# A change to a kernel

A Trainium2 kernel in raw Bass. Each change is traced through the code before it is run; then its result is given, and at the end why.

## The inputs

From the reference program:

~~~python
D_MODEL = 1024
BATCH = 1
SEQ = 256
DEPTH = 2
GRID_W = 64
CTX_LEN = 256
EPS = 1e-6
ROPE_THETA = 10000.0
Q_BLOCK = 128
FOURIER_WIDTH = D_MODEL // 4
FOURIER_GROUPS = 4
FOURIER_GROUP_DIM = FOURIER_WIDTH // FOURIER_GROUPS
DIFF_WIDTH = D_MODEL - FOURIER_WIDTH
DIFF_HEAD_DIM = 64
DIFF_V_DIM = 2 * DIFF_HEAD_DIM
DIFF_HEADS = DIFF_WIDTH // DIFF_V_DIM
IN_WIDTH_EVEN = 3 * DIFF_WIDTH + FOURIER_WIDTH
ATTN_SCALE = DIFF_HEAD_DIM ** -0.5
LAMBDA_STD = 0.1
CONV_WIDTH = 31
D_FF = -(-8 * D_MODEL // (3 * 256)) * 256
N_A_LAYERS = DEPTH // 2
N_B_LAYERS = DEPTH - N_A_LAYERS
D_RNN = D_MODEL
RG_HEADS = 4
RG_BLOCK = D_RNN // RG_HEADS
CONV_W = 4
RG_C = 8.0
HEAD_DIM = 128
N_HEADS = D_MODEL // HEAD_DIM
D_ATT = N_HEADS * HEAD_DIM
MOBA_BLOCK = 256
MOBA_TOPK = 3
Q_CHUNK = 16
NEG_INF = -1e30
_drawn_inputs = setup_inputs
def setup_inputs(seed=0):
    out = dict(first_inputs(seed))
    for name, value in second_inputs(seed + 1).items():
        if name != "x":
            out[name + "_2"] = value
    return out
def setup_inputs(seed=0):
    import zlib
    import numpy as np
    out = dict(_drawn_inputs(seed))
    spreads = {}
    factors = {'ev_lambda_q2': 8.0,
     'od_pw1_b': 8.0,
     'od_dw_b': 6.042,
     'od_ln_g': 3.55,
     'od_ln_b': 7.726,
     'od_pw2_b': 5.187,
     'norm_g_2': 5.685,
     'rg_conv_b_2': 7.574,
     'rg_b_a_2': 8.0,
     'rg_b_x_2': 8.0,
     'kv_norm_g_2': 8.0,
     'kv_mod_b_2': 8.0,
     'final_norm_g_2': 2.795}
    for name, (base, spread) in spreads.items():
        noise = np.random.default_rng([zlib.crc32(name.encode()), seed]).standard_normal(out[name].shape)
        drawn = base * np.exp(spread * noise) if base else spread * noise
        out[name] = jnp.asarray(drawn.astype(out[name].dtype))
    for name, factor in factors.items():
        out[name] = (out[name] * factor).astype(out[name].dtype)
    return out
~~~

## The kernel

This version passes the check below. Parts that the changes do not touch are left out, as marked.

~~~python
from contextlib import ExitStack
import concourse.bass as bass
from concourse import mybir
F32 = mybir.dt.float32
R32 = mybir.dt.float32r
BF16 = mybir.dt.bfloat16
ALU = mybir.AluOpType
ACT = mybir.ActivationFunctionType
AX_X = mybir.AxisListType.X
P = 128
D = 1024
KT = D // P
S = 256
NT = S // P
EPS = 1e-6
D_FF = 2816
DIFF_W = 768
HEADS = DIFF_W // P
KEYS = 2 * S
SUB_SCALE = 1.0 - 0.2
# ... lines 21 to 104 left out
def build(nc, t_in, out):
    with ExitStack() as ctx:
        sems = {}
        def sem(name):
            if name not in sems:
                sems[name] = ctx.enter_context(nc.semaphore(name))
            return sems[name]
        def seen(kind, stage, n):
            return sem(kind), STEPS_BEFORE[kind, stage] + n
# ... lines 114 to 118 left out
        w_hi = [place(f"w_hi{i}", [P, UNIT], (48 + 8 * i) * KB, R32) for i in range(N_SPLIT)]
# ... lines 120 to 123 left out
        xT_hi = place("xT_hi", [P, KT, S], 164 * KB, R32)
        xT_lo = place("xT_lo", [P, KT, S], 172 * KB, R32)
        x = place("x", [P, NT, D], 180 * KB)
        S1 = 188 * KB
        xn = place("xn", [P, NT, D], S1)
# ... lines 129 to 139 left out
        ident = small("ident", [P, P])
# ... lines 141 to 146 left out
        four_g = small("four_g", [P, 2, 2, P])
# ... lines 148 to 152 left out
        a_col = small("a_col", [P, KT])
        b_col = small("b_col", [P, KT])
        ss = small("ss", [P, 12])
        ms = small("ms", [P, 12])
        rstd = small("rstd", [P, 12])
# ... lines 158 to 196 left out
        o_tok = place("o_tok", [P, NT, DIFF_W], S1)
        o_full = place("o_full", [P, HEADS, S], BIG + 40 * KB)
        dft = place("dft", [P, NT, 512], 196 * KB)
        ftT = place("ftT", [P, 2, 512], BIG)
# ... lines 201 to 251 left out
        bank = [ctx.enter_context(nc.psum_tensor(f"bank{i}", [P, 512], F32)) for i in range(8)]
# ... lines 253 to 257 left out
        s_hi, s_lo, s_used = sem("w_hi"), sem("w_lo"), sem("w_used")
# ... lines 259 to 262 left out
        def pc(name, k=0, n=1):
            return pcol[:, COL[name] + k:COL[name] + k + n]
# ... lines 265 to 268 left out
        def _(sp):
# ... lines 270 to 296 left out
            ada = t_in["ada_w"]
# ... lines 298 to 345 left out
            for t in range(NT):
                sp.wait_ge(sem("result"), t + 1)
                sp.dma_start(out[0, t * P:(t + 1) * P, :], xn[:, t, :]).then_inc(sem("stored"), 16)
            sp.wait_ge(sem("stored"), 16 * NT)
        @block.gpsimd
        def _(pool):
# ... lines 352 to 355 left out
            pool.memset(eps_col[:, :], EPS).then_inc(sem("filled"), 1)
            pool.wait_ge(sem("filled"), 3)
            def pow_half(stage, n):
                pool.wait_ge(*seen("ms", stage, 1))
                pool.tensor_tensor(rstd[:, 0:n], ms[:, 0:n], neg_half[:, 0:n], ALU.pow).then_inc(sem("rstd"), 1)
            def pow_heads(part, a, b):
                pool.wait_ge(*seen("ms", "sub", part))
                pool.tensor_tensor(rstd[:, a:b], ms[:, a:b], neg_half[:, a:b], ALU.pow).then_inc(sem("rstd"), 1)
            def pow_tiles(stage):
                for t in range(NT):
                    pool.wait_ge(*seen("ms", stage, t + 1))
                    pool.tensor_tensor(rstd[:, t:t + 1], ms[:, t:t + 1], neg_half[:, t:t + 1], ALU.pow).then_inc(sem("rstd"), 1)
            def load_job(q, w, col, units=range(4), i=None):
                for j in units:
                    a = 4 * q + j
                    if a >= N_ALAND:
                        pool.wait_ge(s_step, at(2 * (a - N_ALAND) + 2, i, 8))
                    pool.dma_start(a_land[j % 2][:, :].rearrange("p (k n) -> p k n", k=2),
                                   kview(w)[:, 2 * j:2 * j + 2, bass.ds(col, D)]).then_inc(a_landed[j % 2], 16)
            def load_bias(q, src):
                for g in range(4):
                    pool.dma_start(row_bias[q][32 * g:32 * g + 32, :],
                                   src[:, 256 * g:256 * g + 256].broadcast_to([32, 256])).then_inc(sem("row_bias_in"), 16)
# ... lines 379 to 392 left out
            def load_gate(name, dst):
                pool.wait_ge(sem("gate_out"), gate_stored("pw2b" if name == "pw2" else name))
                pool.dma_start(dst[:, :], gate_dram[name][0:1, :].broadcast_to([P, D])).then_inc(sem("gate_in"), 16)
            ada_b, mod_b = t_in["ada_b"], t_in["mod_b_2"]
            ada = [t_in["ada_w"][n] for n in range(2)]
# ... lines 398 to 400 left out
            for q in range(3):
                load_job(q, ada[0], (q + 2) * D, range(2))
# ... lines 403 to 405 left out
                load_job(q, ada[0], (q + 2) * D, range(2, 4))
            pool.wait_ge(sem("turn"), 12)
            load_bias(0, ada_b[0:1, 2 * D:3 * D])
            gate_rows(0)
# ... lines 410 to 421 stand in the diff
            load_bias("pw2b", t_in["od_pw2_b"])
            def load_row(name, dst, landed_sem):
                src = t_in[name]
                if len(src.shape) == 1:
                    src = src.rearrange("(a n) -> a n", a=1)
                pool.dma_start(dst[:, :], src[0:1, :].broadcast_to([P, D])).then_inc(sem(landed_sem), 16)
            def zero_ffn():
                pool.memset(zeros[:, :], 0.0).then_inc(sem("zeros"), 1)
            pow_tiles("n_ffn0")
            load_job(4, ada[1], 0, range(2))
            zero_ffn()
            pool.wait_ge(*seen("lo", "sub", HEADS))
            pool.wait_ge(sem("four_y"), 1)
# ... lines 435 to 437 left out
            for h in range(2):
                for c in range(4):
                    pool.dma_start(pw1_bias[:, c, 256 * h:256 * h + 256],
                                   t_in["od_pw1_b"][0:1, D * h + 256 * c:D * h + 256 * c + 256].broadcast_to([P, 256])).then_inc(sem("conv_in"), 16)
# ... lines 442 to 456 left out
            pool.wait_ge(*seen("ss", "n_pw1", 2 * NT))
            pool.dma_start(waves[:, :, :], t_in["k_waves"].rearrange("(t p) n -> p t n", p=P)).then_inc(sem("conv_in"), 16)
            pool.dma_start(back[:, :, :], t_in["k_back"].rearrange("c p n -> p c n")).then_inc(sem("conv_in"), 16)
            pool.wait_ge(*seen("lo", "n_pw1", NT * KT))
# ... lines 461 to 488 left out
            pool.tensor_tensor(rstd[:, 4:4 + NT], ms[:, 4:4 + NT], neg_half[:, 0:NT], ALU.pow).then_inc(sem("rstd"), 1)
# ... lines 490 to 512 left out
        def _(act):
            def split_hi(u, i=None):
# ... lines 515 to 518 left out
                if u >= N_SPLIT:
                    act.wait_ge(s_used, at(u - N_SPLIT + 1, i, 6))
                act.activation(w_hi[u % N_SPLIT][:, :], w_land[n % N_LAND][:, :], ACT.Copy).then_inc(s_hi, 1)
            def job_copy(q, i=None):
# ... lines 523 to 527 left out
                elif q == 3:
                    act.wait_ge(sem("gate_out"), gate_stored("out"))
                src = JOB_ROWS.get(q, COLS)
                if i is not None:
                    act.activation(kept_rows[:, bass.ds(i * 256, 256)], COLS[:, 256:512], ACT.Copy).then_inc(sem("rows_kept"), 1)
                act.activation(job_rows[:, :], src[:, 256:512], ACT.Copy).then_inc(s_rows, 1)
            def norm_square(stage, src, junk):
                for t in range(NT):
                    act.activation(junk[:, t, :], src[:, t, :], ACT.Square,
                                   accum_out=ss[:, t:t + 1]).then_inc(sem("ss"), 1)
            def half_squares(stage, residual_steps, ns=range(2 * NT), tiles_first=False):
                for n in ns:
                    t, c = (n // 2, n % 2) if tiles_first else (n % 2, n // 2)
                    act.wait_ge(sem("xres"), residual_steps + n + 1)
                    if n >= 2:
                        act.wait_ge(*seen("ss", stage, n - 1))
                    if n >= 2 and stage == "n_rg":
# ... lines 545 to 553 stand in the diff
                act.wait_ge(landed[n % N_LAND], 32 * (n // N_LAND + 1))
                act.wait_ge(s_used, u - N_SPLIT + 1)
                for h, done in ((0, sem("w_hi_half")), (1, s_hi)):
                    cols = slice(UNIT // 2 * h, UNIT // 2 * h + UNIT // 2)
                    act.activation(w_hi[u % N_SPLIT][:, cols], w_land[n % N_LAND][:, cols], ACT.Copy).then_inc(done, 1)
            def tile_hi(stage, full, hi, shift, banks, unit, residual_steps=None):
                def upper(t, k):
                    cols = slice(t * P, t * P + P)
                    act.wait_ge(*seen("tr", stage, KT * t + 8))
                    act.activation(full[:, k, cols], bank[banks[t][1]][:, P * (k - 4):P * (k - 4) + P], ACT.Identity,
                                   scale=a_col[:, k:k + 1], bias=mc(shift, k, 1)).then_inc(sem("act_full"), 1)
                for t in range(NT):
# ... lines 566 to 568 left out
                    for k in range(KT):
                        if (t, k) == (0, 4) and residual_steps is not None:
                            half_squares(stage, residual_steps, (3,))
                        act.wait_ge(*(seen("full", stage, 4 * t + k + 1) if k < 4 else seen("act_full", stage, 4 * t + k - 3)))
                        act.activation(hi[:, k, cols], full[:, k, cols], ACT.Copy).then_inc(sem("hi"), 1)
# ... lines 574 to 584 left out
            def load_rows(g):
                r = 0
                for name, n in ROW_GROUPS[g]:
                    if name in ("mod_b_2_0", "mod_b_2_1"):
                        layer = int(name[-1])
# ... lines 590 to 595 left out
            act.dma_start(ident[:, :], t_in["k_ident"]).then_inc(sem("ident_in"), 16)
# ... lines 597 to 612 left out
            for n, name in enumerate(("ev_lambda_q1", "ev_lambda_k1", "ev_lambda_q2", "ev_lambda_k2")):
                act.dma_start(lam_in[:, n, :], t_in[name][0:1, :].broadcast_to([P, 64])).then_inc(sem("consts_in"), 16)
# ... lines 615 to 629 left out
            def turns(c):
# ... lines 631 to 637 left out
            for c in range(5):
# ... lines 639 to 644 left out
                if c == 0:
                    act.wait_ge(sem("ctx_in"), 16)
                    act.wait_ge(*seen("rstd", "n_x", 1))
                    norm_square("n_ctx", ctx_x, ctx_junk)
                if c == 1:
                    act.wait_ge(sem("four_gmm"), 1)
                    act.activation(four_g[:, :, :, :].rearrange("p c f n -> p (c f n)"), bank[2][:, :], ACT.Copy).then_inc(sem("four_gs"), 1)
# ... lines 652 to 654 left out
                if c == 1:
                    act.wait_ge(*seen("lo", "n_ctx", KT))
# ... lines 657 to 662 left out
                if c == 2:
                    act.wait_ge(s_used, 6)
                    for t in range(NT):
                        act.activation(k_ctx[:, t, :], bank[2 + t][:, :], ACT.Copy).then_inc(sem("in_act"), 1)
                if c == 3:
                    act.wait_ge(s_used, 8)
# ... lines 669 to 672 left out
            ITS = [(h, t) for h in range(HEADS) for t in range(NT)]
            def exps(n):
                for c in range(2):
# ... lines 676 to 678 left out
                    act.activation(prob[:, n % 2, c, :], bank[2 * (n % 2) + c][:, :], ACT.Exp, scale=0.125,
                                   bias=nb[:, n % 2, c:c + 1], accum_out=esum[:, n % 2, c:c + 1]).then_inc(sem("d_exp"), 1)
            def head_out(n):
                h, t = ITS[n]
                act.wait_ge(sem("d_pv"), n + 1)
                o = o_tok[:, t, h * P:h * P + P]
                act.activation(o, bank[o_bank(n)][:, 0:P], ACT.Copy, scale=rsum[:, n % 2, 0:1]).then_inc(sem("d_o"), 1)
                if n >= 2:
                    act.wait_ge(*seen("ss", "sub", n - 1))
                act.wait_ge(sem("d_o"), n + 1)
                act.activation(sq_junk[:, n % 2, :], o, ACT.Square,
                               accum_out=ss[:, n:n + 1]).then_inc(sem("ss"), 1)
            def spectrum_rows(f):
                act.wait_ge(sem("four_ft"), f + 1)
                act.activation(ftT[:, f, :], bank[f][:, :], ACT.Copy).then_inc(sem("four_fts"), 1)
            def late_values(src):
                act.wait_ge(*((s_used, 10) if src == 0 else (sem("in_ctx"), 1)))
                for t in range(NT):
                    act.activation(v_tok[:, (NT if src == 0 else 0) + t, 256:768], bank[6 + t][:, :], ACT.Copy).then_inc(sem("in_act"), 1)
            act.wait_ge(sem("in_ctx"), 1)
            exps(0)
            late_values(1)
# ... lines 701 to 721 stand in the diff
            def dense_out(stage, after, residual_steps):
                split_hi(BASE[stage] + 2)
                split_hi(BASE[stage] + 3)
                split_hi(BASE[stage] + 4)
                half_squares(after, residual_steps, (0, 1, 2))
# ... lines 727 to 730 left out
            dense_out("out", "n_ffn0", 0)
# ... lines 732 to 735 left out
            def ffn(layer, loops, first_job):
                base = BASE[f"ffn{layer}"]
                off = layer * FCH
                tile_hi(f"n_ffn{layer}", xfull, xT_hi, 6 * layer + 3, AFTER_DENSE, base + 2, 8 * layer)
                def silu(c, u, i=None):
                    act.wait_ge(s_used, at(u + 2, i, 6))
# ... lines 742 to 793 left out
            for n in range(NT * KT):
                k, cols = n % KT, slice(n // KT * P, n // KT * P + P)
                act.wait_ge(sem("ln_norm"), n + 1)
                act.activation(xfull[:, k, cols], csq[:, k, cols], ACT.Silu, scale=pc("od_ln_g", k),
                               bias=pc("od_ln_b", k)).then_inc(sem("full"), 1)
                act.wait_ge(*seen("full", "ln", n + 1))
                act.activation(xT_hi[:, k, cols], xfull[:, k, cols], ACT.Copy).then_inc(sem("hi"), 1)
# ... lines 801 to 804 left out
            def rg_rows(c):
                act.wait_ge(s_used, base + 2 * c + 2)
# ... lines 807 to 862 left out
            act.wait_ge(s_used, base + 7)
# ... lines 864 to 867 left out
            for k in range(4, KT):
                act.wait_ge(*seen("full", "rg", k + 1))
                act.activation(xT_hi[:, k, :], y_full[:, k, :], ACT.Copy).then_inc(sem("hi"), 1)
            dense_out("rg_out", "n_kv", 16)
            tile_hi("n_kv", kv_full, xT_hi, V_KV, AFTER_DENSE, BASE["kv"] + 2, 16)
            def copies(stage, c, dst):
# ... lines 874 to 878 left out
                act.wait_ge(s_used, BASE[stage] + 2 * c + 2)
# ... lines 880 to 910 left out
            def gate_rows(c):
                act.wait_ge(s_used, base + 2 * c + 2)
# ... lines 913 to 935 left out
            for c in range(2):
                for t in range(NT):
                    part = ag[:, t, 512 * c:512 * c + 512]
                    act.activation(part, part, ACT.Silu).then_inc(sem("ag_silu"), 1)
            for k in range(KT):
                act.wait_ge(*seen("tr", "ao", 4 * (k // 2) + 4))
                act.activation(xT_hi[:, k, :], bank[4 + k // 2][:, 256 * (k % 2):256 * (k % 2) + 256], ACT.Copy).then_inc(sem("hi"), 1)
                act.wait_ge(*seen("lo", "ao", k + 1))
            dense_out("att_out", "n_last", 20)
        @block.vector
        def _(dve):
            count = [0]
            def link(ins):
                count[0] += 1
                ins.then_inc(sem("dve_chain"), 1)
                dve.wait_ge(sem("dve_chain"), count[0])
# ... lines 952 to 958 left out
            def job_units(q, units, i=None, es=range(2)):
                c = 0 if JOBS[q] < V_MOD0 else 2
                for j in units:
                    dve.wait_ge(a_landed[j % 2], at(16 * (2 * q + j // 2 + 1), i, 32))
                    for e in es:
                        n = 2 * j + e
                        w = a_land[j % 2][:, e * D:e * D + D]
                        if n == 0:
                            if q >= 1:
                                dve.wait_ge(s_sums, at(q, i, 1))
                            ins = dve.tensor_scalar(job_sum[:, :], w, silu_c[:, c, n:n + 1], None, ALU.mult)
                        else:
                            dve.wait_ge(s_step, at(8 * q + n, i, 8))
                            ins = dve.scalar_tensor_tensor(out=job_sum[:, :], in0=w, scalar=silu_c[:, c, n:n + 1],
                                                           in1=job_sum[:, :], op0=ALU.mult, op1=ALU.add)
                        ins.then_inc(s_step, 1)
            def job_cols(q, i=None):
                v = JOBS[q]
                dve.wait_ge(*((s_sums, q + 1) if q < 3 else (s_red, at(turned_upto(q), i, 1))))
                if i is None:
# ... lines 979 to 988 left out
            def norm_stats(stage, src, dst, n=NT, width=D):
                dve.wait_ge(*seen("ss", stage, n))
                dve.tensor_scalar(ms[:, 0:n], ss[:, 0:n], 1.0 / width, EPS, ALU.mult, ALU.add).then_inc(sem("ms"), 1)
                dve.wait_ge(*seen("rstd", stage, 1))
                if dst is not None:
                    for t in range(NT):
# ... lines 995 to 1005 stand in the diff
                    if not whole and k % 2 == 0:
                        dve.wait_ge(*seen("tr", stage, 2 * k + 4))
                    src = banks[k // 2][:, 256 * (k % 2):256 * (k % 2) + 256]
                    if b is None:
                        ins = dve.tensor_scalar(full[:, k, :], src, a(k), None, ALU.mult)
                    else:
                        ins = dve.tensor_scalar(full[:, k, :], src, a(k), b(k), ALU.mult, ALU.add)
                    ins.then_inc(sem("full"), 1)
                    if n >= 1:
                        low(n - 1)
                low(len(ks) - 1)
            parts_done = [0]
            def residual(c, t, b, wait):
                cols = slice(512 * c, 512 * c + 512)
                part = tmp[:, parts_done[0] % 2, :]
                parts_done[0] += 1
                dve.wait_ge(*wait)
                link(dve.tensor_tensor(part, bank[b][:, :], gate[:, cols], ALU.mult))
                dve.tensor_tensor(x[:, t, cols], x[:, t, cols], part, ALU.add).then_inc(sem("xres"), 1)
            def tile_mean(stage, t, squares):
                dve.wait_ge(*seen("ss", stage, squares))
                mean_sq = ms[:, t:t + 1]
                if stage == "n_rg":
# ... lines 1029 to 1037 left out
                    dve.scalar_tensor_tensor(out=mean_sq, in0=ms[:, 4 + t:5 + t], scalar=EPS, in1=ss[:, 9 + 2 * t:10 + 2 * t],
                                             op0=ALU.mult, op1=ALU.add).then_inc(sem("ms"), 1)
                else:
                    link(dve.tensor_tensor(mean_sq, ss[:, 2 * t:2 * t + 1], ss[:, 2 * t + 1:2 * t + 2], ALU.add))
                    dve.tensor_scalar(mean_sq, mean_sq, 1.0 / D, EPS, ALU.mult, ALU.add).then_inc(sem("ms"), 1)
            def tile_normed(stage, t):
                dve.wait_ge(*seen("rstd", stage, t + 1))
                dve.tensor_scalar(xn[:, t, :], x[:, t, :], rstd[:, t:t + 1], None, ALU.mult).then_inc(sem("xn"), 1)
# ... lines 1046 to 1053 left out
            def tile_operand(stage, full, hi, lo, shift, banks, between, unit, squares=2 * NT):
                def low(n):
                    t, k = n // KT, n % KT
                    cols = slice(t * P, t * P + P)
                    dve.wait_ge(*seen("hi", stage, n + 1))
                    dve.tensor_tensor(lo[:, k, cols], full[:, k, cols], hi[:, k, cols].bitcast(F32),
                                      ALU.subtract).then_inc(sem("lo"), 1)
                for n in range(NT * KT):
# ... lines 1062 to 1071 left out
                    if k < 4:
                        if k == 0:
                            dve.wait_ge(*seen("tr", stage, n + 4))
                        dve.tensor_scalar(full[:, k, t * P:t * P + P], bank[banks[t][0]][:, P * k:P * k + P],
                                          a_col[:, k:k + 1], mc(shift, k, 1), ALU.mult, ALU.add).then_inc(sem("full"), 1)
# ... lines 1077 to 1134 left out
            ITS = [(h, t) for h in range(HEADS) for t in range(NT)]
            def row_max(n):
                b = n % 2
                if n >= 2:
                    dve.wait_ge(sem("d_exp"), 2 * (n - 1))
# ... lines 1140 to 1158 left out
            plan = [((s_used, 2), 0, 512, 0), ((s_used, 4), 2, 256, 2), ((sem("in_lat"), 1), 0, 512, 4),
# ... lines 1160 to 1179 left out
            full_lo("n_ctx", ctx_full, ctxT_hi, ctxT_lo, bank[4:8], lambda k: b_col[:, k:k + 1],
                    lambda k: mcol_ctx[:, k:k + 1], whole=True)
            split_lo(5)
            take(1)
            job_units(0, range(1))
            split_lo(6)
            take(2)
            job_units(0, (1,))
            split_lo(7)
            job_units(0, (2,))
            split_lo(8)
            job_units(0, (3,))
            job_units(1, (0,))
            softplus_lambda()
            take(3)
            job_units(1, (1,))
            split_lo(9)
# ... lines 1197 to 1202 stand in the diff
                    row_max(n + 1)
                if n == 0:
                    job_units(2, (0, 1))
                dve.wait_ge(sem("d_exp"), 2 * n + 2)
                if n >= 2:
                    dve.wait_ge(sem("d_o"), n - 1)
                link(dve.reciprocal(rsum[:, b, :], esum[:, b, :]))
                link(dve.tensor_scalar(rsum[:, b, 1:2], rsum[:, b, 1:2], esum[:, b, 0:1], lam_tmp[:, 5:6], ALU.mult, ALU.mult))
# ... lines 1211 to 1213 left out
                                         in1=prob[:, b, 0, :], op0=ALU.mult, op1=ALU.add).then_inc(sem("d_diff"), 1)
                if n == 0:
                    split_lo(10)
                if n in (1, 2):
# ... lines 1218 to 1240 stand in the diff
                                  xT_hi[:, HEADS + f, :].bitcast(F32), ALU.subtract).then_inc(sem("four_lo"), 1)
# ... lines 1242 to 1249 stand in the diff
                    dve.wait_ge(sem("x_bias"), 2 * NT)
                residual(0, 0, 0, seen("part", stage, 1))
                residual(0, 1, 1, (s_used, BASE[stage] + 2))
                split_lo(BASE[stage] + 4)
                residual(1, 0, 2, seen("part", stage, 2))
# ... lines 1255 to 1260 left out
                return [(1, 1, 3, (s_used, BASE[stage] + 4))]
            mod_cols(pc("ffn_norm_g", 0, KT), 4)
            left = dense_residual("out", "n_ffn0")
            def ffn(layer, loops, first_job, left):
                base = BASE[f"ffn{layer}"]
                off = layer * FCH
                tile_operand(f"n_ffn{layer}", xfull, xT_hi, xT_lo, 6 * layer + 3, AFTER_DENSE, left, base + 2)
                def hidden(c, i=None):
                    for t in range(NT):
                        dve.wait_ge(sem("silu_g"), at(2 * (off + c) + t + 1, i, 4))
                        dve.tensor_tensor(hid[:, t, :], silu_g[:, t, :], bank[t][:, 256:512], ALU.mult).then_inc(sem("hid"), 1)
                def hidden_lo(c, i=None):
                    dve.wait_ge(sem("hT_hi"), at(off + c + 1, i, 2))
                    dve.tensor_tensor(hT_lo[:, :, :].rearrange("p k s -> p (k s)"), bank[6][:, :],
# ... lines 1275 to 1282 stand in the diff
                def pair(done, q, i, following=True):
                    for b in range(2):
                        u = base + 2 + 6 * done + 3 * b
                        c = 1 + 2 * done + b
                        split_lo(u + 2, i)
                        split_lo(u + 3, i)
                        hidden(c, i)
                        if b == 1 - layer:
                            split_lo(u + 4, i)
                            if following:
                                job_units(q + 1, (0,), i)
                            hidden_lo(c, i)
                            job_cols(q, i)
                            if following:
                                job_units(q + 1, (1,), i)
                        else:
                            job_units(q + layer, (2,), i)
# ... lines 1300 to 1333 left out
            def glu(c):
                dve.wait_ge(s_used, BASE["pw1"] + 2 * c + 2)
# ... lines 1336 to 1417 left out
            def ln_low(n):
                k, cols = n % KT, slice(n // KT * P, n // KT * P + P)
                dve.wait_ge(*seen("hi", "ln", n + 1))
                dve.tensor_tensor(xT_lo[:, k, cols], xfull[:, k, cols], xT_hi[:, k, cols].bitcast(F32),
                                  ALU.subtract).then_inc(sem("lo"), 1)
# ... lines 1423 to 1436 left out
            dve.tensor_scalar(half_bias[:, :], pc("rg_b_x_2", 0, KT), 0.5, None, ALU.mult).then_inc(sem("half_bias"), 1)
# ... lines 1438 to 1482 left out
                                  ALU.subtract).then_inc(sem("lo"), 1)
# ... lines 1484 to 1495 left out
                    dve.tensor_tensor(y_full[:, k, :], uc[:, k, :], gT[:, k, :], ALU.mult).then_inc(sem("full"), 1)
# ... lines 1497 to 1559 left out
            for k in range(KT):
                dve.wait_ge(*seen("hi", "ao", k + 1))
                dve.tensor_tensor(xT_lo[:, k, :], bank[4 + k // 2][:, 256 * (k % 2):256 * (k % 2) + 256],
                                  xT_hi[:, k, :].bitcast(F32), ALU.subtract).then_inc(sem("lo"), 1)
# ... lines 1564 to 1567 left out
            for t in range(NT):
                if t == 1:
                    tile_normed("n_last", 1)
                dve.wait_ge(*seen("xn", "n_last", t + 1))
                dve.tensor_tensor(xn[:, t, :], xn[:, t, :], last_gate[:, :], ALU.mult).then_inc(sem("result"), 1)
        @block.tensor
        def _(pe):
# ... lines 1575 to 1578 left out
            def unit_wait(u, i=None):
                pe.wait_ge(s_lo, at(u + 1, i, 6))
            def half(u, j, hi, lo, banks, last=None, ready=None, ts=range(NT), ks=range(4), part=False):
                wh = w_hi[u % N_SPLIT][:, :].rearrange("p (k n) -> p k n", k=4)
                wl = w_lo[u % N_SPLIT][:, :].rearrange("p (k n) -> p k n", k=4)
                for t in ts:
                    for k in ks:
                        if ready is not None and ADDS[ready]["lo"] == NT * KT:
                            pe.wait_ge(*seen("lo", ready, KT * t + 4 * j + k + 1))
                        elif ready is not None and t == 0:
                            pe.wait_ge(*seen("lo", ready, min(4 * j + k + 1, ADDS[ready]["lo"])))
                        kt = 4 * j + k
                        ins = three(banks[t][:, :], hi[:, kt, t * P:t * P + P], lo[:, kt, t * P:t * P + P],
                                    wh[:, k, :], wl[:, k, :], kt == 0, kt == KT - 1)
                    if part and j == 1 and t == 0:
                        ins.then_inc(sem("part"), 1)
                if last is not None:
                    ins.then_inc(last, 1)
                return ins
            def turn_norm(stage, src, banks):
                pe.wait_ge(*seen("xn", stage, NT))
                for k in range(KT):
                    for t in range(NT):
                        pe.transpose(banks[k // 2][:, 256 * (k % 2) + t * P:256 * (k % 2) + t * P + P],
                                     src[:, t, k * P:k * P + P], ident[:, :]).then_inc(sem("tr"), 1)
            def turn_tile(stage, t, banks):
                pe.wait_ge(*seen("xn", stage, t + 1))
                for k in range(KT):
                    pe.transpose(bank[banks[t][k // 4]][:, P * (k % 4):P * (k % 4) + P],
                                 xn[:, t, k * P:k * P + P], ident[:, :]).then_inc(sem("tr"), 1)
            def first_chunk(stage, u, banks, turned=False):
                if not turned:
                    turn_tile(stage, 0, banks)
                for j in range(2):
                    unit_wait(u + j)
# ... lines 1614 to 1617 left out
            def gate_mid(stage):
                def mid():
                    if stage == "rg_out":
                        pe.wait_ge(sem("rg_turned"), 8)
                    if stage == "out":
                        pe.wait_ge(sem("four_lo"), 2)
                return mid
# ... lines 1625 to 1649 left out
            def turn_rows(g, dst):
                pe.wait_ge(sem(f"prow{g}"), 16 * len(ROW_GROUPS[g]))
                n = sum(k for _, k in ROW_GROUPS[g])
                pe.transpose(dst[:, 0:n], prow[0:n, g, :], ident[0:n, 0:n]).then_inc(sem("prow_tr"), 1)
# ... lines 1654 to 1698 left out
            for c in range(4):
                for side, (event, b) in enumerate(events[c]):
                    for name, n in bank_read[event]:
                        pe.wait_ge(sem(name), n)
                    for j in range(2):
                        u = 2 * c + j
                        if side == 0:
                            unit_wait(u)
                        hi, lo = (xT_hi, xT_lo) if side == 0 else (ctxT_hi, ctxT_lo)
                        if c == 2 and side == 1 and j == 0:
                            pe.wait_ge(*seen("lo", "n_ctx", KT))
                        last = s_used if side == len(events[c]) - 1 else None
                        ins = half(u, j, hi, lo, bank[b:b + 2], last, "n_x" if c == 0 else None)
                        if (c, side, j) == (3, 0, 0):
                            job_sums(0)
                    if last is None:
                        ins.then_inc(sem("in_lat"), 1)
                    if c == 1:
                        pe.wait_ge(*seen("full", "n_ctx", KT))
                    if c >= 1 and side == 0:
                        turn_heads(c - 1)
                if c == 0:
# ... lines 1721 to 1724 left out
                        for f in range(2):
                            ins = pe.matmul(bank[2][:, 256 * m + P * f:256 * m + P * f + P], four_c[:, m, :], four_w[:, f, :],
                                            start=True, stop=True)
                    ins.then_inc(sem("four_gmm"), 1)
# ... lines 1729 to 1734 stand in the diff
                if n >= 2:
                    pe.wait_ge(sem("d_exp"), 2 * (n - 1))
                for c in range(2):
                    pe.matmul(bank[2 * b + c][:, :], qT[64 * c:64 * c + 64, h, t * P:t * P + P],
                              kT[64 * c:64 * c + 64, h, :], start=True, stop=True).then_inc(sem("d_s"), 1)
            def turn_diff(n):
# ... lines 1741 to 1743 left out
                elif n == 5:
                    pe.wait_ge(sem("d_o"), 4)
                else:
                    pe.wait_ge(sem("d_diffT"), n if n < 5 else n - 1)
                for k in range(4):
                    ins = pe.transpose(bank[turn_bank(n)][:, k * P:k * P + P], diff[:, n % 2, k * P:k * P + P], ident[:, :])
                ins.then_inc(sem("d_turn"), 1)
            def diff_v(n):
# ... lines 1752 to 1757 left out
                else:
                    pe.wait_ge(sem("d_o"), n if n < 4 else n - 1)
# ... lines 1760 to 1763 left out
            def late_value_products(src, j, ts=range(NT)):
                u = 8 + j
                unit_wait(u)
                hi, lo = (xT_hi, xT_lo) if src == 0 else (ctxT_hi, ctxT_lo)
                return half(u, j, hi, lo, bank[6:8], s_used if src == 0 and 1 in ts else None, None, ts)
            def token_spectra(f):
                if f == 0:
                    pe.wait_ge(sem("dft_in"), 16)
                    pe.wait_ge(sem("f_tok"), 2)
                    pe.wait_ge(sem("d_exp"), 2 * (len(ITS) - 1))
# ... lines 1774 to 1786 left out
            late_value_products(1, 1).then_inc(sem("in_ctx"), 1)
            for n in range(len(ITS)):
                if n + 2 < len(ITS):
                    scores(n + 2)
# ... lines 1791 to 1796 stand in the diff
                    diff_v(n - 1)
                if n == 0:
                    pe.wait_ge(sem("in_act"), 8)
                if n < 4:
                    late_value_products(0, n // 2, (n % 2,))
                if n == 4:
# ... lines 1803 to 1829 stand in the diff
                            for j in range(2):
                                if t == 0:
                                    unit_wait(u + j)
                                half(u + j, j, xT_hi, xT_lo, banks, s_used if t == 1 else None, ready, (t,), part=True)
                    elif c == 1 and parts and n_chunks == 2:
                        for t in range(NT):
                            for j in range(2):
                                if t == 0:
                                    unit_wait(u + j)
                                last = s_used if t == 1 else None
                                if (t, j) != (1, 1) or norm_after is None:
                                    half(u + j, j, xT_hi, xT_lo, banks, last, None, (t,), part=True)
                                else:
                                    half(u + 1, 1, xT_hi, xT_lo, banks, None, None, (1,), (0, 1))
                                    turn_tile(norm_after, 0, AFTER_DENSE)
                                    half(u + 1, 1, xT_hi, xT_lo, banks, last, None, (1,), (2, 3))
                    else:
                        for j in range(2):
                            unit_wait(u + j)
                            begun = (stage, c, j) == ("rg_out", 0, 0)
                            half(u + j, j, xT_hi, xT_lo, banks, s_used, ready if c == 0 else None, range(begun, NT),
                                 part=parts and n_chunks == 2)
                            if (c, j) == (0, 0) and mid is not None:
                                mid()
                            if within is not None:
                                within(c, j)
                            if (c, j) == job[:2]:
                                job_sums(job[2])
                            if job and (c, j) == (job[0], 1) and job[2] not in GATES:
# ... lines 1859 to 1865 stand in the diff
                def up(c, u, i=None):
                    for j in range(2):
                        unit_wait(u + j, i)
                        half(u + j, j, xT_hi, xT_lo, bank[0:2], s_used)
                def down(c, u, i=None, last=False):
                    unit_wait(u, i)
# ... lines 1872 to 1877 left out
                    for n, (k, h, t) in enumerate(order):
# ... lines 1879 to 1881 left out
                        if last and n in (1, 3, 5):
                            ins.then_inc(sem("part"), 1)
                    ins.then_inc(s_used, 1)
# ... lines 1885 to 1897 left out
                pe.wait_ge(sem("zeros"), layer + 1)
# ... lines 1899 to 1995 left out
            def pw1_after(c):
                if c == 0:
# ... lines 1998 to 2000 left out
                    pe.matmul(bank[7][:, 0:KT], ones[:, :], pc("od_dw_b", 0, KT), start=True, stop=True).then_inc(sem("dw_bias_mm"), 1)
# ... lines 2002 to 2085 left out
                                 xn[:, t, k * P:k * P + P], ident[:, :]).then_inc(sem("tr"), 1)
# ... lines 2087 to 2148 left out
                                 ao[:, t, k * P:k * P + P], ident[:, :]).then_inc(sem("tr"), 1)
# ... lines 2150 to 2152 left out
def constants():
    import numpy as np
    ident = np.eye(P, dtype=np.float32)
# ... lines 2156 to 2204 left out
~~~

## The check

Each version is built for the chip and then run in the instruction-level simulator with its race detector on. The run must end, and the outputs must be finite and agree with the reference within bounds. A version can fail by a data race, a semaphore race, a deadlock, NaN or inf, wrong values, a read of memory that it has not written, or a refusal by the build. The simulator fills memory that was never written with NaN and refuses most reads of bytes that still belong to an earlier tile.

## Change 1, to the kernel above

~~~diff
--- before.py
+++ after.py
@@ -410,12 +410,11 @@
             load_job(3, ada[0], 5 * D, range(2))
             pool.wait_ge(sem("rot"), 16)
             pool.dma_start(mask[:, :], t_in["k_mask"]).then_inc(sem("mask_in"), 16)
-            load_job(3, ada[0], 5 * D, (2,))
-            pow_heads(1, 0, 10)
-            pow_heads(2, 10, 12)
+            load_job(3, ada[0], 5 * D, range(2, 4))
+            pow_heads(1, 0, 8)
+            pow_heads(2, 8, 12)
             pool.wait_ge(sem("four_ft"), 2)
             load_gate("out", gate)
-            load_job(3, ada[0], 5 * D, (3,))
             pool.wait_ge(sem("d_o"), 2 * HEADS)
             load_bias(3, ada_b[0:1, 5 * D:6 * D])
             load_bias(6, ada_b[1:2, 2 * D:3 * D])
@@ -545,9 +544,9 @@
                         act.wait_ge(sem("ss_final"), n - 1)
                     act.activation(sq_half[:, n % 2, :], x[:, t, 512 * c:512 * c + 512], ACT.Square,
                                    accum_out=ss[:, 2 * t + c:2 * t + c + 1]).then_inc(sem("ss"), 1)
-            def full_hi(stage, full, hi, ks=range(KT)):
+            def full_hi(stage, full, hi, ks=range(KT), first=0):
                 for n, k in enumerate(ks):
-                    act.wait_ge(*seen("full", stage, n + 1))
+                    act.wait_ge(*seen("full", stage, first + n + 1))
                     act.activation(hi[:, k, :], full[:, k, :], ACT.Copy).then_inc(sem("hi"), 1)
             def split_halves(u):
                 n = u + ADA0
@@ -701,21 +700,24 @@
             for n in range(len(ITS)):
                 if n + 1 < len(ITS):
                     exps(n + 1)
+                else:
+                    spectrum_rows(0)
+                    spectrum_rows(1)
                 act.wait_ge(sem("d_turn"), n + 1)
                 if n >= 2:
                     act.wait_ge(sem("d_pv"), n - 1)
                 act.activation(diffT[:, n % 2, :, :].rearrange("p k s -> p (k s)"), bank[turn_bank(n)][:, :], ACT.Copy).then_inc(sem("d_diffT"), 1)
                 if n == 11:
-                    spectrum_rows(0)
+                    full_hi("sub", o_full, xT_hi, range(2))
                 if n >= 1:
                     head_out(n - 1)
                 if n == 2:
                     split_hi(11)
                 if n == 3:
                     late_values(0)
+            full_hi("sub", o_full, xT_hi, range(2, 4), 2)
             head_out(len(ITS) - 1)
-            spectrum_rows(1)
-            full_hi("sub", o_full, xT_hi, range(HEADS))
+            full_hi("sub", o_full, xT_hi, range(4, HEADS), 4)
             act.wait_ge(sem("four_y"), 1)
             for f in range(2):
                 act.activation(xT_hi[:, HEADS + f, :], bank[6][:, 256 * f:256 * f + 256], ACT.Copy).then_inc(sem("four_hi"), 1)
@@ -995,11 +997,11 @@
                         dve.tensor_scalar(dst[:, t, :], src[:, t, :], rstd[:, t:t + 1], None, ALU.mult).then_inc(sem("xn"), 1)
             def mod_cols(g, v_scale):
                 link(dve.scalar_tensor_tensor(out=a_col[:, :], in0=mc(v_scale), scalar=1.0, in1=g, op0=ALU.add, op1=ALU.mult))
-            def full_lo(stage, full, hi, lo, banks, a, b, ks=range(KT), turns=2 * KT, whole=False):
+            def full_lo(stage, full, hi, lo, banks, a, b, ks=range(KT), turns=2 * KT, whole=False, first=0):
                 if whole:
                     dve.wait_ge(*seen("tr", stage, turns))
                 def low(n):
-                    dve.wait_ge(*seen("hi", stage, n + 1))
+                    dve.wait_ge(*seen("hi", stage, first + n + 1))
                     dve.tensor_tensor(lo[:, ks[n], :], full[:, ks[n], :], hi[:, ks[n], :].bitcast(F32),
                                       ALU.subtract).then_inc(sem("lo"), 1)
                 for n, k in enumerate(ks):
@@ -1197,6 +1199,16 @@
             job_units(1, (2, 3))
             job_cols(1)
             row_max(0)
+            def heads_mean(h0, h1):
+                a, b = 2 * h0, 2 * h1
+                dve.wait_ge(*seen("ss", "sub", b))
+                dve.tensor_scalar(ms[:, a:b], ss[:, a:b], 1.0 / P, EPS, ALU.mult, ALU.add).then_inc(sem("ms"), 1)
+            def heads_normed(part, h0, h1):
+                dve.wait_ge(*seen("rstd", "sub", part))
+                r = rstd[:, 2 * h0:2 * h1].rearrange("p (h t) -> p t h", t=NT)
+                for t in range(NT):
+                    o = o_tok[:, t, h0 * P:h1 * P].rearrange("p (h e) -> p h e", e=P)
+                    dve.tensor_tensor(o, o, r[:, t, :].unsqueeze(2).broadcast_to([P, h1 - h0, P]), ALU.mult).then_inc(sem("xn"), 1)
             for n, (h, t) in enumerate(ITS):
                 b = n % 2
                 if n + 1 < len(ITS):
@@ -1218,23 +1230,21 @@
                     job_units(2, (n + 1,))
                 if n == 3:
                     split_lo(11)
+                if n == 4:
+                    job_units(3, (0,))
                 if n == 5:
                     job_cols(2)
-                if n >= 10:
-                    job_units(3, (n - 10,))
-            def heads_normed(part, h0, h1):
-                a, b = 2 * h0, 2 * h1
-                dve.wait_ge(*seen("ss", "sub", b))
-                dve.tensor_scalar(ms[:, a:b], ss[:, a:b], 1.0 / P, EPS, ALU.mult, ALU.add).then_inc(sem("ms"), 1)
-                dve.wait_ge(*seen("rstd", "sub", part))
-                r = rstd[:, a:b].rearrange("p (h t) -> p t h", t=NT)
-                for t in range(NT):
-                    o = o_tok[:, t, h0 * P:h1 * P].rearrange("p (h e) -> p h e", e=P)
-                    dve.tensor_tensor(o, o, r[:, t, :].unsqueeze(2).broadcast_to([P, h1 - h0, P]), ALU.mult).then_inc(sem("xn"), 1)
-            heads_normed(1, 0, HEADS - 1)
-            heads_normed(2, HEADS - 1, HEADS)
-            link(dve.tensor_scalar(a_col[:, 0:1], pc("ev_subln_g"), SUB_SCALE, None, ALU.mult))
-            full_lo("sub", o_full, xT_hi, xT_lo, bank[2:5], lambda k: a_col[:, 0:1], None, range(HEADS), 12)
+                if n in (5, 6):
+                    job_units(3, (1,), None, (n - 5,))
+                if n == 9:
+                    heads_mean(0, 4)
+                if n == 10:
+                    heads_normed(1, 0, 4)
+                    link(dve.tensor_scalar(a_col[:, 0:1], pc("ev_subln_g"), SUB_SCALE, None, ALU.mult))
+            full_lo("sub", o_full, xT_hi, xT_lo, bank[2:5], lambda k: a_col[:, 0:1], None, range(4))
+            heads_mean(4, HEADS)
+            heads_normed(2, 4, HEADS)
+            full_lo("sub", o_full, xT_hi, xT_lo, bank[2:5], lambda k: a_col[:, 0:1], None, range(4, HEADS), first=4)
             dve.wait_ge(sem("four_hi"), 2)
             for f in range(2):
                 dve.tensor_tensor(xT_lo[:, HEADS + f, :], bank[6][:, 256 * f:256 * f + 256],
@@ -1242,8 +1252,6 @@
             dve.wait_ge(s_cols, cols_upto(2))
             def dense_residual(stage, after):
                 split_lo(BASE[stage] + 2)
-                if stage == "out":
-                    job_units(3, (2,))
                 split_lo(BASE[stage] + 3)
                 dve.wait_ge(sem("gate_in"), gate_landed(stage))
                 if stage == "pw2":
@@ -1275,8 +1283,10 @@
                                       hT_hi[:, :, :].rearrange("p k s -> p (k s)").bitcast(F32),
                                       ALU.subtract).then_inc(sem("hT_lo"), 1)
                 if layer == 0:
+                    job_units(3, (2,))
+                hidden(0)
+                if layer == 0:
                     job_units(3, (3,))
-                hidden(0)
                 split_lo(base + 3)
                 hidden_lo(0)
                 job_units(first_job, range(2) if layer == 0 else range(2, 4))
@@ -1729,6 +1739,14 @@
                     turn_norm("n_ctx", ctx_x, bank[4:8])
                     pe.wait_ge(sem("four_gs"), 1)
             ITS = [(h, t) for h in range(HEADS) for t in range(NT)]
+            def turn_heads_out(heads):
+                if heads[0] == 0:
+                    pe.wait_ge(sem("d_exp"), 2 * len(ITS))
+                pe.wait_ge(*seen("xn", "sub", NT if heads[0] == 0 else 2 * NT))
+                for h in heads:
+                    for t in range(NT):
+                        pe.transpose(bank[2 + h // 2][:, 256 * (h % 2) + t * P:256 * (h % 2) + t * P + P],
+                                     o_tok[:, t, h * P:h * P + P], ident[:, :]).then_inc(sem("tr"), 1)
             def scores(n):
                 h, t = ITS[n]
                 b = n % 2
@@ -1791,6 +1809,8 @@
                 else:
                     token_spectra(n - 10)
                 turn_diff(n)
+                if n == 11:
+                    turn_heads_out(range(4))
                 if n == 6:
                     pe.wait_ge(s_cols, cols_upto(2))
                 if n >= 1:
@@ -1803,27 +1823,34 @@
                     pe.wait_ge(sem("in_act"), 10)
                     job_reduce(2)
             diff_v(len(ITS) - 1)
-            pe.wait_ge(sem("d_exp"), 2 * len(ITS))
-            for h in range(HEADS):
-                pe.wait_ge(*seen("xn", "sub", NT if h < HEADS - 1 else 2 * NT))
-                for t in range(NT):
-                    pe.transpose(bank[2 + h // 2][:, 256 * (h % 2) + t * P:256 * (h % 2) + t * P + P],
-                                 o_tok[:, t, h * P:h * P + P], ident[:, :]).then_inc(sem("tr"), 1)
-            pe.wait_ge(sem("four_fts"), 2)
-            pe.wait_ge(sem("d_o"), len(ITS) - 1)
-            for f in range(2):
-                for n in range(2):
-                    ins = pe.matmul(bank[6][:, 256 * f:256 * f + 256], four_g[:, n, f, :],
-                                    ftT[:, f, 256 * n:256 * n + 256], start=n == 0, stop=n == 1)
-            ins.then_inc(sem("four_y"), 1)
+            def out_chunk(u, banks):
+                pe.wait_ge(sem("four_fts"), 2)
+                unit_wait(u)
+                half(u, 0, xT_hi, xT_lo, banks, None, "sub", (0,))
+                pe.wait_ge(sem("d_o"), len(ITS) - 1)
+                for f in range(2):
+                    for n in range(2):
+                        ins = pe.matmul(bank[6][:, 256 * f:256 * f + 256], four_g[:, n, f, :],
+                                        ftT[:, f, 256 * n:256 * n + 256], start=n == 0, stop=n == 1)
+                ins.then_inc(sem("four_y"), 1)
+                half(u, 0, xT_hi, xT_lo, banks, None, None, (1,), (0, 1))
+                turn_heads_out(range(4, HEADS))
+                half(u, 0, xT_hi, xT_lo, banks, s_used, None, (1,), (2, 3))
+                unit_wait(u + 1)
+                half(u + 1, 1, xT_hi, xT_lo, banks, None, "sub", (0,), (0, 1))
+                pe.wait_ge(sem("four_lo"), 2)
+                half(u + 1, 1, xT_hi, xT_lo, banks, None, None, (0,), (2, 3), part=True)
+                half(u + 1, 1, xT_hi, xT_lo, banks, s_used, None, (1,))
             def dense(stage, n_chunks, ready=None, after=None, before=None, parts=True, job=(), turn_banks=None,
-                      norm_after=None, mid=None, within=None):
+                      norm_after=None, mid=None, within=None, first=None):
                 for c in range(n_chunks):
                     if before is not None:
                         before(c)
                     u = BASE[stage] + 2 * c
                     banks = bank[2 * (c % 2):2 * (c % 2) + 2]
-                    if c == 0 and turn_banks is not None:
+                    if c == 0 and first is not None:
+                        first(u, banks)
+                    elif c == 0 and turn_banks is not None:
                         first_chunk(ready, u, turn_banks, turn_banks == AFTER_DENSE)
                     elif c == 0 and ready == "ln":
                         for t in range(NT):
@@ -1859,7 +1886,7 @@
                                 job_turn(job[2])
                     if after is not None:
                         after(c)
-            dense("out", 2, "sub", mid=gate_mid("out"), norm_after="n_ffn0")
+            dense("out", 2, "sub", first=out_chunk, norm_after="n_ffn0")
             def ffn(layer, loops, first_job):
                 base = BASE[f"ffn{layer}"]
                 off = layer * FCH
~~~

### Trace

1. Hunks in order.
- Pool: job 3 loads units 2 and 3 together; `pow_heads` splits 0:8 / 8:12; the late unit-3 load goes.
- `full_hi`, `full_lo`: new offset `first` into `full` and `hi`.
- ACT: `spectrum_rows(0)` and `(1)` move to the top of n=11 (banks 0, 1, `ftT`); `full_hi` "sub" becomes 2+2+2.
- DVE: `heads_mean` at n=9; `heads_normed` and `a_col` at n=10; `full_lo` in two calls; job 3 at n=4, 5, 6 and in ffn 0.
- PE: `turn_heads_out(range(4))` at n=11 (banks 2, 3); `out_chunk` replaces chunk 0 of "out" (banks 0, 1, 4, 6); `mid` dropped.

2. Pool and job 3. Does the unit-3 load wait for something after the head statistics? a = 14 and 15; with two landing slots (`j % 2`) the waits are `s_step` 26 and 28. DVE gives 26 at n=4 (unit 0, both e), then `(n - 5,)` gives 27 at n=5 and 28 at n=6. `pow_heads(1, ...)` then needs `ms` from n=9. The loads are clear before that.

3. `job_units(3, (0,))` starts with `s_sums` 3, so it depends on `job_reduce(2)` at PE n=4. PE there passes `scores(6)` (`d_exp` 10, exps 0..4, ACT n=3), `turn_diff(4)` (`d_diffT` 4; the fifth diff is signalled by DVE before its n==4 block), `diff_v(3)`, and `in_act` 10 from `late_values(0)` at ACT n=3. None needs DVE beyond that block. Overwriting `job_sum` sits behind the same wait, so job 2's sum has been consumed.

4. Statistics. `heads_mean(0, 4)` waits for `ss` 8, which is `head_out(7)` at ACT n=8, needing `d_pv` 8 from PE n=8. DVE n=9 does not starve these. Pool writes `rstd[:, 0:8]`; DVE at n=10 waits for "sub" 1. Count of `r`: 8 columns as (4 h, 2 t), matching heads 0..3. ACT is then writing heads 4 and 5 of `o_tok`, which are other bytes; the squares of heads 0..3 have finished because `ss` 8 is the last of them. Part 2 covers 8:12 after `ss` 12. Totals stay `ms` 2, `rstd` 2, `xn` 4.

5. PE n=11. Banks 2 and 3 were last written by `scores(11)` and read by `row_max(11)` and `exps(11)`. The wait `d_exp` 24 is met at ACT n=10, whose bias comes from `row_max(11)` at the start of DVE n=10, ahead of `heads_normed`. So both readers are past, and `xn` 2 follows in the same DVE trip. Transposes of heads 0..3 fill exactly banks 2 and 3. They come after `turn_diff(11)`, so `d_turn` 12 is not held up by them.

6. ACT n=11: `four_ft` 2 needs `token_spectra(1)`, earlier in PE n=11. Then `d_turn` 12, `diffT`, `full_hi` for k=0, 1. DVE n=11 needs `d_exp` 24 and `d_o` 10 (`head_out(9)`, ACT n=10), then makes `full` 1 after `tr` 4. DVE: full 1, full 2, low(0) on hi 1, full 3 after `tr` 8, low(1) on hi 2, full 4, low(2) on hi 3. ACT supplies hi 1 and 2, then `head_out(10)`: `d_pv` 11 comes from `diff_v(10)`, which PE issues after the transposes and which needs only older outputs. Then hi 3 and 4, with `first`=2 asking for full 3 and 4, already made. `head_out(11)` needs `diff_v(11)`, issued before `out_chunk`. No cycle appears.

7. Second part: DVE reaches `heads_mean(4, HEADS)` after lo 4; `xn` 4; `turn_heads_out(range(4, HEADS))` gives `tr` 12; the k=4 wait is 2*4+4 = 12, reading `banks[2]` = bank 4. `ks[n]` on `range(4, 6)` is 4, 5; hi waits 5, 6; ACT waits full 5, 6. The PE work ahead of these transposes needs lo 4, `four_fts` 2, `d_o` 11 and `unit_wait(u)`, all available without them.

8. Is bank 4 free, and bank 6? `xn` 4 implies `ss` 12, hence every `head_out` and every `diffT` copy, so bank 4 has no reader left. Bank 6 used to follow all heads; now `d_o` 11 guards it. `o_bank` is left out. The printed waits (`d_o` n-1 from n=4, `turn_diff(5)` on `d_o` 4, `s_cols` before `diff_v(5)`) indicate alternation over 6 and 7, with odd n in 7. Then bank 6 held n=10, whose copy is the eleventh `d_o`. The retained wait fits.

9. `out_chunk` arithmetic. t=0: kt 0..3 from unit u into bank 0, lo waits 1..4. t=1: k 0, 1 then 2, 3 into bank 1, start at kt 0. `s_used` +1. Unit u+1: t=0 k 0, 1 with lo waits 5, 6; then `four_lo` 2 before kt 6, 7, `part` +1; t=1 `s_used` +1. Each bank receives eight kt, once each. `residual` wants `part` 1 here and 2 from chunk 1. Bank 0 and 1 spectra are read before `four_fts` 2. The open bank-1 group is not touched by transposes in bank 4, because flags clear per bank. The dropped `gate_mid` wait is restated. Units match `split_lo(10)` and `split_lo(11)`, late values being 8 and 9.

10. `four_lo` chain: ACT after hi 6 waits `four_y` 1, issued early; DVE waits `four_hi` 2. It closes. Chunk 1 reuses banks 2 and 3 after lo 6, which implies DVE read them.

11. Feed-forward: `s_step` 30 now comes after `tile_operand`, 32 after `hidden(0)`. Pool's `load_job(4, ..., range(2))` waits for 30 and 32 before `zero_ffn()`, and PE waits for `zeros`. If that PE wait preceded the first up product, `hidden(0)` would never run. Lines 1885 to 1897, just before the wait, are left out. The zeroed accumulation banks probably include the transposed-input banks, so the zeroing would naturally follow the first chunk, but this is inferred.

12. Lifetimes. `xT_hi` is rewritten after `s_used` 10, waited for in `late_values(0)`; `xT_lo` follows through `hi`. `a_col` has no printed ACT reader in this span and its write is linked. `ftT` (BIG) is written before `d_turn` 12, and `o_full` (BIG + 40 KB) before `diff_v(10)` and `diff_v(11)` finish reading `diffT` and `v_tok`. Their neighbours' addresses are left out. Query and key operands under `ftT` would be safe, since `four_ft` follows `scores(11)`; `prob` there, or `v_tok` or `diffT` under heads 0..3 of `o_full`, could race.

13. Legality: PE writes only PSUM, Pool touches only SBUF, and shapes keep their old forms. The Trainium skill's PSUM page (bank × quadrant) is respected by steps 5 and 8.

14. Weighing: counts, banks and waits close throughout. The riskiest printed access is the transposes into banks 2 and 3, closed by `pe.wait_ge(sem("d_exp"), 2 * len(ITS))`. Unseen residue: overlap under `o_full` or `ftT` (a race) and the position of the `zeros` wait (a deadlock). The forecast is a pass.

Verdict before the run: it passes the check (chance of passing: 77 in 100).

### Result

The version passed the check. It also gave the right result on a Trainium2 chip.

## Why change 1 passed

A near version failed with a data race:

~~~text
RaceCondition: Single-core race (core 0)
WRITE(w_hi2_57) without proper synchronization with prior op READ(w_hi2_57) which is PE instruction #698, but this WRITE is only synchronized with PE instructions through #689.
Prior Instruction I-5260 :  PE Matmult out=[dt.float32@bank1_set:[[512, 128], [1, 512]]] in=[dt.float32r@w_hi2_57_set:[[2048, 128], [1, 512]], dt.float32r@xT_lo_65_set+1152:[[2048, 128], [1, 128]]] start_tensor_calc=False stop_tensor_calc=False tile_size=(128, 128) tile_position=(0, 0) 
[cut]
~~~

From that version to this one:

~~~diff
--- before.py
+++ after.py
@@ -1838,5 +1838,5 @@
                 half(u, 0, xT_hi, xT_lo, banks, s_used, None, (1,), (2, 3))
                 unit_wait(u + 1)
-                half(u + 1, 1, xT_hi, xT_lo, banks, s_used, "sub", (0,), (0, 1))
+                half(u + 1, 1, xT_hi, xT_lo, banks, None, "sub", (0,), (0, 1))
                 pe.wait_ge(sem("four_lo"), 2)
                 half(u + 1, 1, xT_hi, xT_lo, banks, None, None, (0,), (2, 3), part=True)
~~~

The code's rule is that `s_used` rises once per weight unit, after the unit's last read. The printed wait that holds ACT's overwrite of a `w_hi` slot behind PE's reads is on that count: `act.wait_ge(s_used, at(u - N_SPLIT + 1, i, 6))`. `out_chunk` cuts unit u+1 = 11 into three `half` calls, and only `half(u + 1, 1, xT_hi, xT_lo, banks, s_used, None, (1,))` signals. Unit 10 brings the count to 11 and unit 11 to 12.

The near version also passed `s_used` on the `(0,), (0, 1)` piece, so the count reached 12 too early. The value of `N_SPLIT` is not printed; with 3, which fits unit 11 in `w_hi2`, `split_hi(BASE[stage] + 4)`, unit 14, writes the same slot and waits for exactly 12. It is likely the writer; the message is cut before naming it.

The message's read fits: bank1, `w_hi2` at offset 0, and `xT_lo` +1152 = 4·256 + 128, which is kt 4, t 1. If `three` issues three products, #689 ends the early piece, six matmuls follow for k 2 and 3, and #698 is the third product of t 1, k 0. PE was ordered only through #689.

The old chunk path signalled once per `half` call, and each call covered a whole unit. The new heads overlap also holds: `pe.wait_ge(sem("d_exp"), 2 * len(ITS))` keeps transposes off banks 2 and 3 until `exps(11)` has read them.

The trace in hindsight. The forecast was right. Step 9 decided it: it counted `s_used` once for each of units 10 and 11. It never followed that count to the `w_hi` overwrite in `split_hi`, the risk the near version exposes. Steps 2 to 7 recount correctly, for example `s_step` 26 and 28, and `tr` 12. 

Step 8 rested on an inferred `o_bank`, step 11 on the left-out place of the `zeros` wait, and step 12 on unprinted addresses. The simulator pass shows no deadlock at `zeros` and no race reported on bank 6, `o_full` or `ftT`. The separate chip run gave the right result, which does not by itself prove every ordering there.

To carry over. When a matmul over one weight unit is cut into several calls, check that the slot-release semaphore is raised once, on the call with the unit's last read, and follow the count to the wait of the instruction that overwrites the slot.
